# A change to a kernel

A Trainium2 kernel in raw Bass. Each change is traced through the code before it is run; then its result is given, and at the end why.

## The inputs

From the reference program:

~~~python
D_MODEL = 2048
BATCH = 1
SEQ = 256
DEPTH = 2
GRID_W = 64
CTX_LEN = 256
ROT_DIM = 64
ROPE_THETA = 10000.0
EPS = 1e-6
BLOCK_Q = 128
MLA_HEADS = 6
MLA_NOPE = 128
MLA_ROPE = ROT_DIM
MLA_V = 128
MLA_Q_RANK = 512
MLA_KV_RANK = 256
NA_HEADS = 5
NA_DIM = 128
WIN_H = 8
WIN_W = 16
DIFF_HEADS = 5
DIFF_QK = ROT_DIM
DIFF_V = 2 * DIFF_QK
MLA_W = MLA_HEADS * MLA_V
NA_W = NA_HEADS * NA_DIM
DIFF_W = DIFF_HEADS * DIFF_V
MIX = MLA_W + NA_W + DIFF_W
IN_SIZES = (MLA_Q_RANK, MLA_KV_RANK, MLA_ROPE,
            NA_W, NA_W, NA_W,
            DIFF_HEADS * 2 * DIFF_QK, DIFF_HEADS * 2 * DIFF_QK, DIFF_W,
            MIX)
IN_WIDTH = int(sum(IN_SIZES))
IN_SPLITS = tuple(int(s) for s in np.cumsum(IN_SIZES)[:-1])
kernel_name = 'hybrid_mla_natten_diff_dit'
_drawn_inputs = setup_inputs
def setup_inputs(seed: int = 0) -> dict:
    key = jax.random.key(seed)
    ks = jax.random.split(key, 20)
    def nrm(k, shape, s):
        return jax.random.normal(k, shape, jnp.float32) * s
    L, D = DEPTH, D_MODEL
    return {
        'x': nrm(ks[0], (BATCH, SEQ, D), 1.0),
        'c': nrm(ks[1], (BATCH, D), 1.0),
        'ctx': nrm(ks[2], (BATCH, CTX_LEN, D), 1.0),
        'c_ctx': nrm(ks[3], (D,), 1.0),
        'w_ada': nrm(ks[4], (L, D, 3 * D), 0.5 * D ** -0.5),
        'b_ada': nrm(ks[5], (L, 3 * D), 0.01),
        'norm_pre': 1.0 + nrm(ks[6], (L, D), 0.02),
        'norm_post': 1.0 + nrm(ks[7], (L, D), 0.02),
        'w_in': nrm(ks[8], (L, D, IN_WIDTH), D ** -0.5),
        'mla_q_norm': 1.0 + nrm(ks[9], (L, MLA_Q_RANK), 0.02),
        'mla_kv_norm': 1.0 + nrm(ks[10], (L, MLA_KV_RANK), 0.02),
        'w_uq': nrm(ks[11], (L, MLA_Q_RANK, MLA_HEADS * (MLA_NOPE + MLA_ROPE)), MLA_Q_RANK ** -0.5),
        'w_ukv': nrm(ks[12], (L, MLA_KV_RANK, MLA_HEADS * (MLA_NOPE + MLA_V)), MLA_KV_RANK ** -0.5),
        'na_rpb': nrm(ks[13], (L, NA_HEADS, 2 * WIN_H - 1, 2 * WIN_W - 1), 0.1),
        'diff_lq1': nrm(ks[14], (L, DIFF_QK), 0.1),
        'diff_lk1': nrm(ks[15], (L, DIFF_QK), 0.1),
        'diff_lq2': nrm(ks[16], (L, DIFF_QK), 0.1),
        'diff_lk2': nrm(ks[17], (L, DIFF_QK), 0.1),
        'diff_subln': 1.0 + nrm(ks[18], (L, DIFF_V), 0.02),
        'w_out': nrm(ks[19], (L, MIX, D), MIX ** -0.5),
    }
def setup_inputs(seed=0):
    import zlib
    import numpy as np
    out = dict(_drawn_inputs(seed))
    spreads = {}
    factors = {'norm_pre': 4.555,
     'norm_post': 6.424,
     'mla_q_norm': 8.0,
     'mla_kv_norm': 8.0,
     'na_rpb': 8.0,
     'diff_subln': 7.524}
    for name, (base, spread) in spreads.items():
        noise = np.random.default_rng([zlib.crc32(name.encode()), seed]).standard_normal(out[name].shape)
        drawn = base * np.exp(spread * noise) if base else spread * noise
        out[name] = __import__('jax').numpy.asarray(drawn.astype(out[name].dtype))
    for name, factor in factors.items():
        out[name] = (out[name] * factor).astype(out[name].dtype)
    return out
~~~

## The kernel

This version passes the check below. Parts that the changes do not touch are left out, as marked.

~~~python
import math
from contextlib import ExitStack
import numpy as np
import concourse.bass as bass
from concourse import mybir
F32 = mybir.dt.float32
F32R = mybir.dt.float32r
ALU = mybir.AluOpType
ACT = mybir.ActivationFunctionType
AX = mybir.AxisListType
P = 128
D = 2048
KT = D // P
CTX = 256
SEQ = 256
TOK = CTX + SEQ
LAT = slice(CTX, TOK)
LAYERS = 2
GRID_W = 64
ROT = 64
THETA = 10000.0
EPS = 1e-6
MLA_H, NA_H, DIFF_H = 6, 5, 5
HEADS = MLA_H + NA_H + DIFF_H
NOPE, ROPE = 128, 64
Q_RANK, KV_RANK = 512, 256
RPB_R, RPB_C = 15, 31
WIN_W = 16
NEG = -1.0e30
C_CQ = 0
C_CKV = Q_RANK
C_KR = C_CKV + KV_RANK
C_NA = C_KR + ROPE
C_DIFF = C_NA + 3 * NA_H * P
C_G = C_DIFF + 3 * DIFF_H * P
IN_W = C_G + HEADS * P
T_ID, T_REV, T_ROT, T_ONE = 0, 128, 256, 384
T_COS, T_SIN, T_MASK, T_SEL = 512, 768, 1024, 1088
T_W = 1090
V_C, V_PRE, V_POST, V_QN, V_KVN, V_SUB, V_N = 0, 32, 64, 96, 104, 108, 110
ADA_UNITS = 3 * D // 512
ADA_FIRST = 2 * D // 512
START_TILES = 4 * ADA_FIRST
LATE = LAYERS * ADA_UNITS - ADA_FIRST
HALVES = 8
PRE_TILES = 7
LAYER_TILES = PRE_TILES + 2 * MLA_H + 4 * NA_H + 4 * DIFF_H + KT
HEAD_TILES = 4
def tables():
# ... lines 50 to 65 left out
    t[:, T_COS:T_COS + SEQ] = np.tile(np.cos(ang), (2, 1))
    t[:, T_SIN:T_SIN + SEQ] = np.tile(np.sin(ang), (2, 1))
# ... lines 68 to 76 left out
    def __init__(self, first, i=0, per=4):
        self.n = first + per * i
        self.split = first % 2
        if first < START_TILES:
            self.raw, self.round = first % 4, first // 4 + (per // 4) * i
        else:
            self.raw, self.round = first % 2, START_TILES // 4 + (first - START_TILES) // 2 + (per // 2) * i
        self.first, self.i, self.per = first, i, per
    def ahead(self, k):
        return Tile(self.first + k, self.i, self.per)
# ... lines 87 to 101 left out
    def bank(self, key, name):
        return self.plan[key][4][name][0]
    def before(self, key, name, i=0):
        uses, _, step, _, at = self.plan[key]
        b, u, _ = at[name]
        return uses[b] + u + step[b] * i
    def filled(self, key, name, i=0):
        _, fills, _, step, at = self.plan[key]
        b, _, f = at[name]
        return fills[b] + f + 1 + step[b] * i
def head_groups(kind, L, j=0):
# ... lines 113 to 132 left out
def score_banks(kind, L):
    if kind == "diff":
        s = [("s_lat0a", 2), ("s_lat0b", 3), ("s_lat1a", 4), ("s_lat1b", 2)]
        return s + ([("s_ctxa", 3), ("s_ctxb", 4)] if L == 0 else [])
    s = [("s_lat0", 2), ("s_lat1", 3)]
    return s + ([("s_ctx", 4)] if L == 0 else [])
# ... lines 139 to 143 left out
    for L in range(LAYERS):
# ... lines 145 to 155 left out
def backbone(nc, table, x, c, ctx_in, c_ctx, w_ada, b_ada, norm_pre, norm_post, w_in, mla_q_norm, mla_kv_norm,
# ... lines 157 to 159 left out
    with stack:
        sem_names = []
        def sem(name):
            sem_names.append(name)
            return stack.enter_context(nc.semaphore(name))
        base = (nc.sbuf_base + 63) // 64 * 64
        KB = 1024
        def at(name, shape, off, dt=F32):
            return nc.alloc_sbuf_tensor_at(name, shape, dt, offset=base + off)
        Z = at("residual_mixed_out", [P, KT, TOK], 0)
# ... lines 170 to 208 left out
        tmp = at("tmp", [P, 4, TOK], off)
        lamr = at("lam_rows", [P, LAYERS * 4, DIFF_QK_], off)
        off += 8 * KB
        rs = at("rstd", [P, TOK], off)
        off += 2 * KB
        vcol = at("vec_cols", [P, V_N], off)
# ... lines 215 to 218 left out
        A = at("scale_cols", [P, LAYERS, KT, 2], off)
        off += 256
        G = at("gate_cols", [P, LAYERS, KT, 2], off)
# ... lines 222 to 249 left out
        ps = [stack.enter_context(nc.psum_tensor(f"bank{b}", [P, 512], F32)) for b in range(8)]
        spill = nc.dram_tensor("residual_spill", [P, KT, TOK], F32, kind="Internal").ap()
# ... lines 252 to 261 left out
        lam_loaded = sem("lam_loaded")
# ... lines 263 to 282 left out
        chi = sem("chi")
        hlo = sem("hlo")
        clo = sem("clo")
        cnorm = sem("cnorm")
# ... lines 287 to 307 left out
        def qcols(L):
            return slice(0, TOK) if L == 0 else LAT
        def act_halves(L):
            return (1, 0) if L == 0 else (1,)
        def mod_groups(L):
            return [(slice(0, TOK), (0, 1))] if L == 0 else [(LAT, (1,)), (slice(0, CTX), (0,))]
        mod0 = [0, KT]
        def row_groups(L):
            return (0, 1, 2) if L == 0 else (0, 1)
        def score_names(kind, L, r):
            nm = ("s_lat0", "s_lat1", "s_ctx")[r]
            return [nm + "a", nm + "b"] if kind == "diff" else [nm]
        def late_unit(kind, i=0):
            return {"pre": (0, 0, ADA_FIRST), "mla": (i + 1, 0, i + ADA_FIRST + 1), "na": (i + 4, 1, i),
                    "diff": (i + 9, 1, i + 5), "out": (i + 13, 1, i + 9)}[kind]
        block = stack.enter_context(nc.Block())
        @block.sync
        def _(sp):
            def load(t, src, dst):
                if t.first >= START_TILES + 2:
                    sp.wait_ge(lo_done, t.n - 1)
                elif t.first >= 4 or not isinstance(t.n, int):
                    sp.wait_ge(lo_done, t.n - 3)
                sp.dma_start(dst, src).then_inc(raw_loaded[t.raw], 16)
            def slot(t, c):
                return raw[:, t.raw, :].rearrange("p (k c) -> p k c", c=c)
            def w_cols(w, L, col):
                return w[L].rearrange("(k p) n -> p k n", p=P)[:, :, col]
            sp.dma_start(tab[:, :], table).then_inc(tab_loaded, 16)
            rows = [(V_C, c.rearrange("a (r p) -> (a r) p", p=P)), (V_C + 16, c_ctx.rearrange("(r p) -> r p", p=P)),
                    (V_PRE, norm_pre.rearrange("l (r p) -> (l r) p", p=P)),
                    (V_POST, norm_post.rearrange("l (r p) -> (l r) p", p=P)),
                    (V_QN, mla_q_norm.rearrange("l (r p) -> (l r) p", p=P)),
                    (V_KVN, mla_kv_norm.rearrange("l (r p) -> (l r) p", p=P)), (V_SUB, diff_subln)]
            sp.dma_start(brows[:, :], b_ada.rearrange("l (r p) -> (l r) p", p=P)).then_inc(vec_loaded, 16)
            for r0, src in rows:
                sp.dma_start(vrows[r0:r0 + src.shape[0], :], src).then_inc(vec_loaded, 16)
            sp.dma_start(xin[:, 0:2, :], ctx_in[0].rearrange("(b p) d -> p b d", p=P)).then_inc(x_loaded, 16)
            sp.dma_start(xin[:, 2:4, :], x[0].rearrange("(b p) d -> p b d", p=P)).then_inc(x_loaded, 16)
            for t in range(4):
                load(Tile(t), ada_src(w_ada, 0, t, 0), slot(Tile(t), 512))
            for L in range(LAYERS):
                for k, v in enumerate((diff_lq1, diff_lk1, diff_lq2, diff_lk2)):
                    src = bass.AP(v.tensor, L * DIFF_QK_, [[0, P], [1, DIFF_QK_]])
                    sp.dma_start(lamr[:, 4 * L + k, :], src).then_inc(lam_loaded, 16)
            for t in range(4):
                load(Tile(4 + t), ada_src(w_ada, 0, t, D), slot(Tile(4 + t), 512))
            with sp.Fori(1, ADA_FIRST // 2) as i:
                for j in range(2):
                    for t in range(4):
                        tl = Tile(4 * j + t, i, 8)
                        load(tl, ada_src(w_ada, 0, t, 512 * i + D * j), slot(tl, 512))
            for L in range(LAYERS):
                for t in range(PRE_TILES):
                    tl = Tile(first[L] + t)
                    load(tl, w_cols(w_in, L, slice(P * t, P * t + P)), slot(tl, P))
                with sp.Fori(0, MLA_H // 2) as i:
                    for j in range(2):
                        tl = Tile(mla0[L] + 2 * j, i)
                        sp.wait_ge(lo_done, tl.n - 1)
                        uq = w_uq[L].rearrange("(k p) n -> p k n", p=P)[:, :, bass.ds((2 * i + j) * (NOPE + ROPE), NOPE + ROPE)]
                        ukv = w_ukv[L].rearrange("(k p) n -> p k n", p=P)[:, :, bass.ds((2 * i + j) * 256, 256)]
                        sp.dma_start(raw[:, tl.raw, 768:1280].rearrange("p (k c) -> p k c", c=256), ukv).then_inc(ukv_loaded, 16)
                        sp.wait_ge(ukv_loaded, 16 * (L * MLA_H + j + 1) + 32 * i)
                        sp.dma_start(raw[:, tl.raw, 0:768].rearrange("p (k c) -> p k c", c=192), uq).then_inc(raw_loaded[tl.raw], 16)
                        tg = tl.ahead(1)
                        load(tg, w_cols(w_in, L, bass.ds(C_G + P * (2 * i + j), P)), slot(tg, P))
                with sp.Fori(0, NA_H) as i:
                    tl = Tile(na0[L], i)
                    for k, col in enumerate((C_NA, C_NA + NA_H * P, C_NA + 2 * NA_H * P, C_G + MLA_H * P)):
                        load(tl.ahead(k), w_cols(w_in, L, bass.ds(col + P * i, P)), slot(tl.ahead(k), P))
                    sp.wait_ge(tile_used, tl.n + 1)
                    for s in range(2):
                        src = bass.AP(na_rpb.tensor, L * NA_H * RPB_R * RPB_C + (5 - s) * RPB_C - 48 + i * (RPB_R * RPB_C),
                                      [[1, 64], [RPB_C, 6], [1, GRID_W]])
                        dst = bt[64 * s:64 * s + 64, :].rearrange("p (r c) -> p r c", c=GRID_W)
                        sp.dma_start(dst, src).then_inc(rpb_loaded, 16)
                with sp.Fori(0, DIFF_H) as i:
                    tl = Tile(diff0[L], i)
# ... lines 387 to 392 left out
            for g in range(8):
                q, blk = g // 2, g % 2
                sp.wait_ge(o_ready, g + 1)
                sp.dma_start(out[0, P * blk:P * blk + P, 512 * q:512 * q + 512],
                             oout[:, blk, 512 * q:512 * q + 512]).then_inc(stored, 16)
            sp.wait_ge(stored, 16 * 8)
        @block.gpsimd
        def _(pool):
            def load_half(unit, m):
                number, L, u = unit
                if not isinstance(number, int) or 8 * number + m >= 2:
                    pool.wait_ge(ada_added, 4 * (HALVES * number + m - 1))
                else:
                    pool.wait_ge(lo_done, START_TILES)
                src = w_ada[L].rearrange("(k p) n -> p k n", p=P)[:, 2 * m:2 * m + 2, bass.ds(512 * u, 512)]
                pool.dma_start(araw[:, m % 2, :].rearrange("p (k c) -> p k c", c=512), src).then_inc(half_loaded[m % 2], 16)
            pool.wait_ge(tab_loaded, 16)
            m = 0
            for L in range(LAYERS):
                for cols, _ in mod_groups(L):
                    for t in range(KT):
                        pool.wait_ge(hhi, m + 1)
                        nc.gpsimd.tensor_tensor(hl[:, t, cols], tmp[:, m % 4, cols], hh[:, t, cols].bitcast(F32),
                                                ALU.subtract).then_inc(hlo, 1)
                        m += 1
                if L == 0:
# ... lines 419 to 442 left out
        def _(act):
            def bank_of(key, name):
                b = banks.bank(key, name)
                return b, ps[b]
            def wait_filled(key, name, i=0):
                b = banks.bank(key, name)
                act.wait_ge(filled[b], banks.filled(key, name, i))
                return b
            def split_hi(t):
                act.wait_ge(raw_loaded[t.raw], 16 * (t.round + 1))
                if not isinstance(t.n, int) or t.n >= 2:
                    act.wait_ge(tile_used, t.n - 1)
                nc.scalar.activation(wh[:, t.split, :], raw[:, t.raw, :], ACT.Copy).then_inc(hi_done, 1)
            act.wait_ge(filled[0], banks.filled("vec", "vt"))
            nc.scalar.activation(tmp[:, 3, 0:32], ps[0][:, 0:32], ACT.Exp, scale=-1.0).then_inc(c_exp, 1)
            act.wait_ge(lam_dot, LAYERS)
            nc.scalar.activation(lexp, ldot, ACT.Exp).then_inc(lam_exp, 1)
            items = dict(xsq=0, ysq=0, root=0, mod=0, ylo=0, c=0, back=0, xnew=0)
            def squares(src, cols):
                k = items["xsq"]
                if k >= 3:
                    act.wait_ge(sq_used, k - 2)
                nc.scalar.activation(sqx[:, k % 3, cols], src, ACT.Square).then_inc(xsq_ready, 1)
                items["xsq"] = k + 1
            def take_root(cols):
                items["root"] += 1
                act.wait_ge(ms_ready, items["root"])
                nc.scalar.activation(rs[:, cols], rs[:, cols], ACT.Sqrt).then_inc(root_ready, 1)
            def modulated_hi(cols):
                for t in range(KT):
                    m = items["mod"]
                    act.wait_ge(hval, m + 1)
                    nc.scalar.activation(hh[:, t, cols], tmp[:, m % 4, cols], ACT.Copy).then_inc(hhi, 1)
                    items["mod"] = m + 1
            def new_squares(cols):
                for t in range(KT):
                    items["xnew"] += 1
                    act.wait_ge(xnew, items["xnew"])
                    squares(Z[:, t, cols], cols)
# ... lines 482 to 506 left out
            def ada_columns(number, key, name):
                act.wait_ge(ada_summed, number + 1)
                b, bank = bank_of(key, name)
                nc.scalar.activation(ada_flat[:, bass.ds(4 * number + 2 * KT, 4), :], bank[:, 0:8].rearrange("p (u s) -> p u s", s=2),
                                     ACT.Copy).then_inc(emptied[b], 1)
            def head(kind, L, i, j, tq, tg, H, D_no):
                key, s = (kind, L), str(j)
                Q = qcols(L)
                scale = {"mla": (NOPE + ROPE) ** -0.5, "na": P ** -0.5, "diff": ROT ** -0.5}[kind]
                def exps(r):
                    act.wait_ge(max_done[r], H + 1)
                    for m, name in enumerate(score_names(kind, L, r)):
                        b, bank = bank_of(key, name + s)
                        if r < 2:
                            nc.scalar.activation(probs[:, m, r, :], bank[:, :], ACT.Exp, bias=nmx[:, m, r, 0:1],
                                                 accum_out=sm[:, m, r, 0:1]).then_inc(emptied[b], 1)
                        else:
                            for t in range(2):
                                e = nc.scalar.activation(probs[:, m, r, 256 * t:256 * t + 256], bank[:, 256 * t:256 * t + 256],
                                                         ACT.Exp, bias=nmx[:, m, r, t:t + 1], accum_out=sm[:, m, r, t:t + 1])
                            e.then_inc(emptied[b], 1)
                if kind == "mla":
                    b = wait_filled(key, "qn" + s, i)
                    nc.scalar.activation(qk[:, 0, Q], ps[b][:, Q], ACT.Copy, scale=scale).then_inc(emptied[b], 1)
                    b = wait_filled(key, "qr" + s, i)
                    nc.scalar.activation(qr[0:64, Q], ps[b][0:64, Q], ACT.Copy, scale=scale).then_inc(emptied[b], 1)
                    b = wait_filled(key, "kn" + s, i)
                    nc.scalar.activation(qk[:, 1, :], ps[b][:, :], ACT.Copy).then_inc(emptied[b], 1)
                    act.wait_ge(tile_used, tq.n + 1)
                    b, bank = bank_of(key, "v" + s)
                    nc.scalar.activation(vT[:, :], bank[:, :], ACT.Copy).then_inc(emptied[b], 1)
                    if L == 0 and j == 0:
                        ada_columns(late_unit(kind, i)[0] - 1, key, "ac0")
# ... lines 540 to 542 left out
                else:
                    act.wait_ge(tile_used, tq.n + 1)
                    b, bank = bank_of(key, "q" + s)
                    nc.scalar.activation(qk[:, 0, Q], bank[:, Q], ACT.Copy, scale=scale).then_inc(emptied[b], 1)
                    split_hi(tq.ahead(2))
                    if L == 0:
                        ada_columns(late_unit(kind, i)[0] - 1, key, "ac0")
                    act.wait_ge(tile_used, tq.ahead(1).n + 1)
                    b, bank = bank_of(key, "k" + s)
                    nc.scalar.activation(qk[:, 1, :], bank[:, :], ACT.Copy).then_inc(emptied[b], 1)
                    split_hi(tq.ahead(3))
                    for r in row_groups(L):
                        exps(r)
                    act.wait_ge(tile_used, tq.ahead(2).n + 1)
                    b, bank = bank_of(key, "v" + s)
                    nc.scalar.activation(vT[:, :], bank[:, :], ACT.Copy).then_inc(emptied[b], 1)
                    split_hi(tq.ahead(4))
                for r in row_groups(L):
# ... lines 561 to 563 left out
                    else:
                        dst, src = ptc[:, :, :], ps[b][:, :].rearrange("p (k q) -> p k q", q=CTX)
                    nc.scalar.activation(dst, src, ACT.Copy).then_inc(emptied[b], 1)
                if kind == "diff":
                    b = wait_filled(key, "o" + s, i)
                    nc.scalar.activation(sq[1][:, Q], ps[b][:, Q], ACT.Square).then_inc(dsq_ready, 1)
                    act.wait_ge(emptied[6], banks.before(key, "ss" + s, i) + 1)
                    nc.scalar.activation(rs[:, Q], rs[:, Q], ACT.Sqrt).then_inc(droot_ready, 1)
                split_hi(tg.ahead(2))
                b7 = "rot" + s if kind != "na" else "o" + s
# ... lines 574 to 578 left out
            for L in range(LAYERS):
                key = ("pre", L)
                Q = qcols(L)
                def pre_tile(t):
                    tl = Tile(first[L] + t)
                    act.wait_ge(tile_used, tl.n + 1)
                    b, bank = bank_of(key, f"t{t}")
                    if t < 6:
                        cols = Q if t < 4 else slice(0, TOK)
                        dst = cqraw[:, t, cols] if t < 4 else kvraw[:, t - 4, cols]
                        squares(bank[:, cols], cols)
                        nc.scalar.activation(dst, bank[:, cols], ACT.Copy).then_inc(emptied[b], 1)
                    else:
                        nc.scalar.activation(kr[:, :], bank[:, :], ACT.Copy).then_inc(emptied[b], 1)
                    split_hi(tl.ahead(2))
                if L == 0:
# ... lines 595 to 597 left out
                else:
                    pre_tile(0)
                    take_root(slice(0, CTX))
                    new_squares(slice(0, CTX))
                    pre_tile(1)
                    take_root(slice(0, CTX))
                    modulated_hi(slice(0, CTX))
                for t in range(2, PRE_TILES):
                    pre_tile(t)
                    if t not in (4, 5):
                        continue
                    nt, dsth = (4, cqh) if t == 4 else (2, kvh)
                    cols = Q if nt == 4 else slice(0, TOK)
                    take_root(cols)
                    act.wait_ge(spilled, 16 * (L + 1))
                    for u in range(nt):
                        items["c"] += 1
                        act.wait_ge(cnorm, items["c"])
                        nc.scalar.activation(dsth[:, u, cols], tmp[:, u % 2, cols], ACT.Copy).then_inc(chi, 1)
                with act.Fori(0, MLA_H // 2) as i:
                    for j in range(2):
                        tq = Tile(mla0[L] + 2 * j, i)
                        head("mla", L, i, j, tq, tq.ahead(1), HEADS * L + j + 2 * i, None)
                with act.Fori(0, NA_H) as i:
                    tq = Tile(na0[L], i)
                    head("na", L, i, 0, tq, tq.ahead(3), HEADS * L + MLA_H + i, None)
                with act.Fori(0, DIFF_H) as i:
                    tq = Tile(diff0[L], i)
                    head("diff", L, i, 0, tq, tq.ahead(3), HEADS * L + MLA_H + NA_H + i, DIFF_H * L + i)
                act.wait_ge(filled[7], banks.filled(("diff", L), "o0", DIFF_H - 1))
                act.dma_start(xback[:, :, :], spill[:, :, LAT]).then_inc(back, 16)
                act.wait_ge(tile_used, out0[L])
                for t in range(KT):
                    if t == KT - 2:
                        act.wait_ge(emptied[7], banks.before(("diff", L), "o0", DIFF_H - 2) + 1)
                    if t == KT - 1:
                        act.wait_ge(emptied[7], banks.before(("diff", L), "o0", DIFF_H - 1) + 1)
                    nc.scalar.activation(hh[:, t, Q], Z[:, t, Q], ACT.Copy).then_inc(yhi, 1)
                act.wait_ge(consts_ready, 2 + L)
                def out_tile(i, k, ahead):
# ... lines 638 to 670 left out
            for g in range(8):
                q, blk = g // 2, g % 2
                b = wait_filled("final", f"o{g}")
                nc.scalar.activation(oout[:, blk, 512 * q:512 * q + 512], ps[b][:, :], ACT.Copy).then_inc(o_ready, 1)
        @block.vector
        def _(dve):
            links = [0]
            step = dict(i=0, per=0, k=0)
            def link(ins):
                step["k"] += 1
                ins.then_inc(dve_chain, 1)
                dve.wait_ge(dve_chain, links[0] + step["k"] + step["per"] * step["i"])
            def begin(i=0, per=0):
                step.update(i=i, per=per, k=0)
            def end(trips=1):
                if step["per"]:
                    assert step["k"] == step["per"], ("links of a step", step["k"])
                links[0] += step["k"] * trips
            def bank_of(key, name):
                b = banks.bank(key, name)
                return b, ps[b]
            def wait_filled(key, name, i=0):
                b = banks.bank(key, name)
                dve.wait_ge(filled[b], banks.filled(key, name, i))
                return b
            def wait_emptied(key, name, i=0):
                b = banks.bank(key, name)
                dve.wait_ge(emptied[b], banks.before(key, name, i) + 1)
            def split_lo(t):
                dve.wait_ge(hi_done, t.n + 1)
                nc.vector.tensor_tensor(wl[:, t.split, :], raw[:, t.raw, :], wh[:, t.split, :].bitcast(F32),
                                        ALU.subtract).then_inc(lo_done, 1)
            begin()
            link(nc.vector.memset(cst[:, :].bitcast(F32), 0.0))
# ... lines 705 to 709 left out
            nc.vector.tensor_copy(bcol[:, :], ps[b][:, P:P + LAYERS * 3 * KT])
            nc.vector.tensor_copy(vcol[:, :], ps[b][:, 0:V_N]).then_inc(emptied[b], 1)
            csv = cst[:, 0:4 * KT].rearrange("p (k e) -> p k e", e=4)
            for s in range(2):
# ... lines 714 to 716 left out
            last.then_inc(c_ready, 1)
            dve.wait_ge(lam_loaded, 16 * 4 * LAYERS)
            for L in range(LAYERS):
                for t in range(2):
# ... lines 721 to 729 left out
            n = dict(root=0, mod=0, c=0, ysq=0, xsq=KT)
            def rstd(src, width, cols, emptied_bank=None, uses=0):
                nc.vector.tensor_scalar(rs[:, cols], src, 1.0 / width, EPS, ALU.mult, ALU.add).then_inc(ms_ready, 1)
                n["root"] += 1
                dve.wait_ge(root_ready, n["root"])
                if emptied_bank is None:
                    link(nc.vector.reciprocal(rs[:, cols], rs[:, cols]))
                else:
                    nc.vector.reciprocal(rs[:, cols], rs[:, cols]).then_inc(emptied[emptied_bank], 1)
                    dve.wait_ge(emptied[emptied_bank], uses)
            def rstd_of(key, name, width, cols):
                b = banks.bank(key, name)
                rstd(ps[b][:, cols], width, cols, b, banks.before(key, name) + 1)
            def ada_step(i):
                for j in range(2):
                    for t in range(4):
                        split_lo(Tile(4 * j + t, i, 8).ahead(2))
                    b = wait_filled("ada", f"col{j}", i)
                    nc.vector.tensor_copy(ada[:, 0, bass.ds(4 * i + KT * j, 4), :],
                                          ps[b][:, 0:8].rearrange("p (u s) -> p u s", s=2)).then_inc(emptied[b], 1)
# ... lines 750 to 758 left out
            def add_bias(L, c0, c1):
                link(nc.vector.tensor_tensor(ada[:, L, c0:c1, :], ada[:, L, c0:c1, :],
                                             bcol[:, 3 * KT * L + c0:3 * KT * L + c1, None].to_broadcast([P, c1 - c0, 2]), ALU.add))
            def scale_columns(L):
                pre = vcol[:, V_PRE + KT * L:V_PRE + KT * L + KT]
                for s in range(2):
                    last = nc.vector.scalar_tensor_tensor(out=A[:, L, :, s], in0=ada[:, L, KT:2 * KT, s], scalar=1.0, in1=pre,
                                                          op0=ALU.add, op1=ALU.mult)
                return last
            def gate_columns(L):
                post = vcol[:, V_POST + KT * L:V_POST + KT * L + KT]
                for s in range(2):
                    last = nc.vector.tensor_tensor(G[:, L, :, s], ada[:, L, 2 * KT:3 * KT, s], post, ALU.mult)
                return last
# ... lines 773 to 783 left out
            def add_halves(unit, h0, h1):
                number = unit[0]
                for h in range(h0, h1):
                    dve.wait_ge(half_loaded[h % 2], 16 * (4 * number + h // 2 + 1))
                    for kk in range(2):
                        k = 2 * h + kk
                        w = araw[:, h % 2, 512 * kk:512 * kk + 512]
                        for s in range(2):
                            c_k = scol[:, KT * s + k:KT * s + k + 1]
                            if k == 0:
                                if s == 0 and not (isinstance(number, int) and number == 0):
                                    dve.wait_ge(ada_summed, number)
                                nc.vector.tensor_scalar(aacc[:, s, :], w, c_k, None, ALU.mult).then_inc(ada_added, 1)
                            else:
                                dve.wait_ge(ada_added, 32 * number + 2 * k + s - 1)
                                nc.vector.scalar_tensor_tensor(out=aacc[:, s, :], in0=w, scalar=c_k, in1=aacc[:, s, :],
                                                               op0=ALU.mult, op1=ALU.add).then_inc(ada_added, 1)
            def modulate(L, cols, halves):
                for t in range(KT):
                    m = n["mod"]
                    v = tmp[:, m % 4, :]
                    if m >= 4:
                        dve.wait_ge(hlo, m - 3)
                    link(nc.vector.tensor_tensor(v[:, cols], Z[:, t, cols], rs[:, cols], ALU.mult))
                    for a in halves:
                        e = stream[a]
                        last = nc.vector.tensor_scalar(v[:, half[a]], v[:, half[a]], A[:, L, t, e:e + 1], ada[:, L, t, e:e + 1],
                                                       ALU.mult, ALU.add)
                    last.then_inc(hval, 1)
                    n["mod"] = m + 1
            def new_residual(cols, part):
                dve.wait_ge(back, 16 * part)
                for t in range(KT):
                    link(nc.vector.tensor_tensor(Z[:, t, cols], Z[:, t, cols], rs[:, cols], ALU.mult))
                    nc.vector.tensor_tensor(Z[:, t, cols], Z[:, t, cols], xback[:, t, :], ALU.add).then_inc(xnew, 1)
            def rope(key, name, i, bufs, rows):
                b = wait_filled(key, name, i)
                nb = bufs.shape[1]
                src = ps[b][rows, 0:256 * nb].rearrange("p (a t) -> p a t", a=nb)
                t = tmp[rows, 0, 0:256 * nb].rearrange("p (a t) -> p a t", a=nb)
                cs, sn = (v[rows, None, :].to_broadcast([src.shape[0], nb, SEQ]) for v in (cos, sin))
                nc.vector.tensor_tensor(t, src, sn, ALU.mult).then_inc(emptied[b], 1)
                link(nc.vector.tensor_tensor(bufs, bufs, cs, ALU.mult))
                dve.wait_ge(emptied[b], banks.before(key, name, i) + 1)
                nc.vector.tensor_tensor(bufs, bufs, t, ALU.add).then_inc(roped, 1)
            def head(kind, L, i, j, tq, tg, H, y_at, D_no):
                key, s = (kind, L), str(j)
                Q = qcols(L)
                steps = SPREAD[kind][j]
                def late_ada(a):
                    if L == 0:
                        h0 = sum(sum(v) for v in SPREAD[kind][:j]) + sum(steps[:a])
                        add_halves(late_unit(kind, i), h0, h0 + steps[a])
                def values():
                    b = wait_filled(key, "vn" + s, i)
                    nc.vector.tensor_copy(vN[:, :, :], ps[b][:, :].rearrange("p (k d) -> p k d", d=P)).then_inc(emptied[b], 1)
                def maxima(r):
                    for m, name in enumerate(score_names(kind, L, r)):
                        b = wait_filled(key, name + s, i)
                        if r < 2:
                            last = nc.vector.tensor_reduce(nmx[:, m, r, 0:1], ps[b][:, :], AX.X, ALU.max, negate=True)
                        else:
                            last = nc.vector.tensor_reduce(nmx[:, m, r, :], ps[b][:, :].rearrange("p (q k) -> p q k", q=2),
                                                           AX.X, ALU.max, negate=True)
                    last.then_inc(max_done[r], 1)
# ... lines 849 to 887 left out
                if kind == "diff":
                    b = wait_filled(key, "ss" + s, i)
                    nc.vector.tensor_scalar(rs[:, Q], ps[b][:, Q], 1.0 / P, EPS, ALU.mult, ALU.add).then_inc(emptied[b], 1)
                late_ada(3)
                split_lo(tg.ahead(2))
# ... lines 893 to 900 left out
                if kind == "diff":
                    b, bank = bank_of(key, "o" + s)
                    nc.vector.scalar_tensor_tensor(out=y, in0=bank[:, Q], scalar=subc[:, L:L + 1], in1=gs[:, Q],
                                                   op0=ALU.mult, op1=ALU.mult).then_inc(emptied[b], 1)
                else:
                    b = wait_filled(key, "o" + s, i)
                    nc.vector.tensor_tensor(y, ps[b][:, Q], gs[:, Q], ALU.mult).then_inc(emptied[b], 1)
            for L in range(LAYERS):
                key = ("pre", L)
                Q = qcols(L)
                begin()
                def ahead(t):
                    split_lo(Tile(first[L] + t + 2))
                def compressed(name, nt, raws, dsth, dstl, v0):
                    cols = Q if name == "ssq" else slice(0, TOK)
                    n["xsq"] += nt
                    dve.wait_ge(sq_used, n["xsq"])
                    rstd_of(key, name, P * nt, cols)
                    for t in range(nt):
                        nc.vector.scalar_tensor_tensor(out=tmp[:, t % 2, cols], in0=raws[:, t, cols], scalar=vcol[:, v0 + t:v0 + t + 1],
                                                       in1=rs[:, cols], op0=ALU.mult, op1=ALU.mult).then_inc(cnorm, 1)
                        n["c"] += 1
                        dve.wait_ge(chi, n["c"])
                        nc.vector.tensor_tensor(dstl[:, t, cols], tmp[:, t % 2, cols], dsth[:, t, cols].bitcast(F32), ALU.subtract).then_inc(clo, 1)
                if L == 0:
                    modulate(0, slice(0, TOK), (0, 1))
                    ahead(0)
                    ahead(1)
                else:
                    ahead(0)
                    rstd_of(("post", 0), "ssy", D, slice(0, CTX))
                    new_residual(slice(0, CTX), 2)
                    ahead(1)
                    n["xsq"] += KT + 1
                    dve.wait_ge(sq_used, n["xsq"])
                    n["xsq"] -= 1
                    rstd_of(key, "ssx1", D, slice(0, CTX))
                    modulate(1, slice(0, CTX), (0,))
                for t in range(2, PRE_TILES):
                    ahead(t)
                    if L == 0 and t < 2 + HALVES // 2:
                        add_halves(late_unit("pre"), 2 * (t - 2), 2 * (t - 1))
                    if t == 4:
                        compressed("ssq", 4, cqraw, cqh, cql, V_QN + 4 * L)
                    elif t == 5:
                        compressed("sskv", 2, kvraw, kvh, kvl, V_KVN + 2 * L)
                rope(key, "rot", 0, kr[0:64, None, LAT], slice(0, 64))
                dve.wait_ge(roped, ropes * L + 1)
                end()
                i_links = LINKS[("mla", L)]
                with dve.Fori(0, MLA_H // 2) as i:
                    begin(i, i_links)
                    for j in range(2):
                        tq = Tile(mla0[L] + 2 * j, i)
                        head("mla", L, i, j, tq, tq.ahead(1), HEADS * L + j + 2 * i, bass.ds(2 * i + j, 1), None)
                end(MLA_H // 2)
                with dve.Fori(0, NA_H) as i:
                    begin(i, LINKS[("na", L)])
                    tq = Tile(na0[L], i)
                    head("na", L, i, 0, tq, tq.ahead(3), HEADS * L + MLA_H + i, bass.ds(MLA_H + i, 1), None)
                end(NA_H)
                if L == 0:
                    begin()
                    dve.wait_ge(emptied[5], banks.before(("na", 0), "ac0", 0) + 1)
                    add_bias(0, 2 * KT, 3 * KT)
                    gate_columns(0).then_inc(consts_ready, 1)
                    end()
# ... lines 968 to 972 left out
                for t in range(KT):
                    dve.wait_ge(yhi, L * KT + t + 1)
                    nc.vector.tensor_tensor(hl[:, t, Q], Z[:, t, Q], hh[:, t, Q].bitcast(F32), ALU.subtract).then_inc(ylo, 1)
                def out_tile(i, k, ahead):
                    dve.wait_ge(ysq_ready, n["ysq"] + 4 * i + k + 1)
                    if isinstance(i, int) and i == 0 and k == 0:
                        nc.vector.tensor_copy(acc[:, Q], sq[0][:, Q]).then_inc(acc_ready, 1)
                    else:
                        dve.wait_ge(acc_ready, n["ysq"] + 4 * i + k)
                        nc.vector.tensor_tensor(acc[:, Q], acc[:, Q], sq[k % 2][:, Q], ALU.add).then_inc(acc_ready, 1)
                    if ahead:
                        split_lo(Tile(out0[L] + k, i).ahead(2))
# ... lines 985 to 1017 left out
        def _(pe):
            def claim(key, name, i=0):
                b = banks.bank(key, name)
                u = banks.before(key, name, i)
                if not isinstance(u, int) or u > 0:
                    pe.wait_ge(emptied[b], u)
                return b, ps[b]
            def wait_emptied(key, name, i=0):
                b = banks.bank(key, name)
                pe.wait_ge(emptied[b], banks.before(key, name, i) + 1)
            def mm3(out_ap, w, slot_, c0, cols_w, xh, xl, k, tok, start, stop):
                a, b = wh[:, slot_, c0:c0 + cols_w], wl[:, slot_, c0:c0 + cols_w]
                nc.tensor.matmul(out_ap, a, xh[:, k, tok], start=start, stop=False)
                nc.tensor.matmul(out_ap, a, xl[:, k, tok], start=False, stop=False)
                return nc.tensor.matmul(out_ap, b, xh[:, k, tok], start=False, stop=stop)
            def project(bank, t, tok, k0=0, k1=KT):
                for k in range(k0, k1):
                    last = mm3(bank[:, tok], None, t.split, P * k, P, hh, hl, k, tok, k == 0, k == KT - 1)
                return last
# ... lines 1037 to 1042 left out
            def add_squares(bank, cols, first_one, last_one):
                k = items["xsq"]
                pe.wait_ge(xsq_ready, k + 1)
                nc.tensor.matmul(bank[:, cols], ones, sqx[:, k % 3, cols], start=first_one, stop=last_one).then_inc(sq_used, 1)
                items["xsq"] = k + 1
            def turn_tokens(d):
                b, bank = claim("x", f"x{d}")
                for blk in range(4):
                    last = nc.tensor.transpose(bank[:, P * blk:P * blk + P], xin[:, blk, P * d:P * d + P], ident)
                last.then_inc(filled[b], 1)
# ... lines 1053 to 1074 left out
            def add_token_squares(d0):
                for d in (d0, d0 + 1):
                    add_squares(ps[banks.bank("sumx", "ssx0")], slice(0, TOK), d == 0, d == KT - 1)
# ... lines 1078 to 1083 left out
            def sum_unit(number, key, name, i=0):
                pe.wait_ge(ada_added, 32 * number + 32)
                _, bank = claim(key, name, i)
                for u in range(4):
                    for s in range(2):
                        last = nc.tensor.matmul(bank[:, 2 * u + s:2 * u + s + 1], aacc[:, s, P * u:P * u + P], ones[:, 0:1],
                                                start=True, stop=True)
                last.then_inc(ada_summed, 1)
            def head(kind, L, i, j, tq, tg, H, NA_no, rope_no, D_no):
                key, s = (kind, L), str(j)
                Q = qcols(L)
# ... lines 1095 to 1120 left out
                def gate(k0, k1):
                    if k0 == 0:
                        pe.wait_ge(lo_done, tg.n + 1)
                        claim(key, "g" + s, i)
                    last = project(ps[banks.bank(key, "g" + s)], tg, Q, k0, k1)
                    if k1 == KT:
                        last.then_inc(tile_used, 1)
                def turn_values():
                    wait_emptied(key, "v" + s, i)
                    b, bank = claim(key, "vn" + s, i)
                    for kt in range(4):
                        last = nc.tensor.transpose(bank[:, P * kt:P * kt + P], vT[:, P * kt:P * kt + P], ident)
                    last.then_inc(filled[b], 1)
# ... lines 1134 to 1182 left out
                else:
                    project(vbank, tv, allt, 14 if kind == "diff" else 12, KT).then_inc(tile_used, 1)
                    gate(0, 4)
                    turn_values()
# ... lines 1187 to 1221 left out
            for L in range(LAYERS):
                key = ("pre", L)
                Q = qcols(L)
                allt = slice(0, TOK)
                def pre_tile(t):
                    tl = Tile(first[L] + t)
                    pe.wait_ge(lo_done, tl.n + 1)
                    b, bank = claim(key, f"t{t}")
                    tok = Q if t < 4 else allt
                    if t == 0 or (L == 1 and t == 4):
                        for k in range(KT):
                            pe.wait_ge(hlo, (KT * L if t == 0 else 2 * KT) + k + 1)
                            last = project(bank, tl, tok, k, k + 1)
                    elif L == 1 and t == 1:
                        _, sbank = claim(key, "ssx1")
                        for k in range(KT):
                            last = project(bank, tl, tok, k, k + 1)
                            if k == KT - 1:
                                last.then_inc(tile_used, 1)
                            if k == 0:
                                sums(0)
                            add_squares(sbank, slice(0, CTX), k == 0, k == KT - 1)
                    elif t == PRE_TILES - 1:
                        project(bank, tl, tok, 0, 4)
                        sums(t - 1)
                        last = project(bank, tl, tok, 4, KT)
                    else:
                        last = project(bank, tl, tok)
                    if not (L == 1 and t == 1):
                        last.then_inc(tile_used, 1)
                        if 0 < t < PRE_TILES - 1:
                            sums(t - 1)
                def sums(t):
                    if t < 6:
                        name = "ssq" if t < 4 else "sskv"
                        if t in (0, 4):
                            claim(key, name)
                        add_squares(ps[banks.bank(key, name)], Q if t < 4 else allt, t in (0, 4), t in (3, 5))
                if L == 1:
                    b, bank = claim(key, "ssx0")
                    for k in range(KT):
                        add_squares(bank, LAT, k == 0, k == KT - 1)
                for t in range(PRE_TILES):
                    pre_tile(t)
                wait_emptied(key, "t6")
                b, bank = claim(key, "rot")
                nc.tensor.matmul(bank[:, 0:256], rotm[0:64, :], kr[0:64, LAT], start=True, stop=True).then_inc(filled[b], 1)
                pe.wait_ge(clo, 6 * L + 4)
                with pe.Fori(0, MLA_H // 2) as i:
                    for j in range(2):
# ... lines 1272 to 1279 left out
                def out_tile(i, k):
                    tl = Tile(out0[L] + k, i)
                    pe.wait_ge(lo_done, tl.n + 1)
                    b, bank = claim(("out", L), f"y{k}", i)
                    if isinstance(i, int) and k == 0:
                        for kk in range(KT):
                            pe.wait_ge(ylo, L * KT + kk + 1)
                            last = project(bank, tl, Q, kk, kk + 1)
                    else:
                        last = project(bank, tl, Q)
                    last.then_inc(tile_used, 1)
# ... lines 1291 to 1304 left out
            for g in range(8):
                q, blk = g // 2, g % 2
                b, bank = claim("final", f"o{g}")
                pe.wait_ge(xnew, 2 * KT * (LAYERS - 1) + 4 * q + 4)
                for dd in range(4):
                    t0 = CTX + P * blk
                    last = nc.tensor.transpose(bank[:, P * dd:P * dd + P], Z[:, 4 * q + dd, t0:t0 + P], ident)
                last.then_inc(filled[b], 1)
DIFF_QK_ = ROT
SPREAD = {"mla": ((2, 0, 0, 2), (2, 0, 0, 2)), "na": ((4, 0, 0, 4),), "diff": ((4, 0, 2, 2),)}
LINKS = {("mla", 0): 14, ("mla", 1): 12, ("na", 0): 6, ("na", 1): 5, ("diff", 0): 14, ("diff", 1): 11}
def ada_src(w_ada, L, quarter, col):
    v = w_ada[L].rearrange("(k p) n -> p k n", p=P)
    return v[:, 4 * quarter:4 * quarter + 4, bass.ds(col, 512)] if not isinstance(col, int) else v[:, 4 * quarter:4 * quarter + 4, col:col + 512]
_INS = ["x", "c", "ctx", "c_ctx", "w_ada", "b_ada", "norm_pre", "norm_post", "w_in", "mla_q_norm", "mla_kv_norm",
        "w_uq", "w_ukv", "na_rpb", "diff_lq1", "diff_lk1", "diff_lq2", "diff_lk2", "diff_subln", "w_out"]
_OUTS = [((1, SEQ, D), "float32")]
def kernel(**inputs):
# ... lines 1323 to 1328 left out
    args = [nc.dram_tensor("in_table_dram", (P, T_W), _mybir.dt.float32, kind="ExternalInput").ap()]
    for name in _INS:
        a = _np.ascontiguousarray(inputs[name])
        arrays[f"in_{name}_dram"] = a
        args.append(nc.dram_tensor(f"in_{name}_dram", a.shape, _mybir.dt.from_np(a.dtype), kind="ExternalInput").ap())
    for i, (shape, dtype) in enumerate(_OUTS):
        dt = _mybir.dt.from_np(_np.dtype(dtype))
        args.append(nc.dram_tensor(f"out_{i}_dram", shape, dt, kind="ExternalOutput").ap())
# ... lines 1337 to 1341 left out
~~~

## The check

Each version is built for the chip and then run in the instruction-level simulator with its race detector on. The run must end, and the outputs must be finite and agree with the reference within bounds. A version can fail by a data race, a semaphore race, a deadlock, NaN or inf, wrong values, a read of memory that it has not written, or a refusal by the build. The simulator fills memory that was never written with NaN and refuses most reads of bytes that still belong to an earlier tile.

## Change 1, to the kernel above

~~~diff
--- before.py
+++ after.py
@@ -342,14 +342,14 @@
             sp.dma_start(brows[:, :], b_ada.rearrange("l (r p) -> (l r) p", p=P)).then_inc(vec_loaded, 16)
             for r0, src in rows:
                 sp.dma_start(vrows[r0:r0 + src.shape[0], :], src).then_inc(vec_loaded, 16)
+            for L in range(LAYERS):
+                for k, v in enumerate((diff_lq1, diff_lk1, diff_lq2, diff_lk2)):
+                    src = bass.AP(v.tensor, L * DIFF_QK_, [[0, P], [1, DIFF_QK_]])
+                    sp.dma_start(lamr[:, 4 * L + k, :], src).then_inc(lam_loaded, 16)
             sp.dma_start(xin[:, 0:2, :], ctx_in[0].rearrange("(b p) d -> p b d", p=P)).then_inc(x_loaded, 16)
             sp.dma_start(xin[:, 2:4, :], x[0].rearrange("(b p) d -> p b d", p=P)).then_inc(x_loaded, 16)
             for t in range(4):
                 load(Tile(t), ada_src(w_ada, 0, t, 0), slot(Tile(t), 512))
-            for L in range(LAYERS):
-                for k, v in enumerate((diff_lq1, diff_lk1, diff_lq2, diff_lk2)):
-                    src = bass.AP(v.tensor, L * DIFF_QK_, [[0, P], [1, DIFF_QK_]])
-                    sp.dma_start(lamr[:, 4 * L + k, :], src).then_inc(lam_loaded, 16)
             for t in range(4):
                 load(Tile(4 + t), ada_src(w_ada, 0, t, D), slot(Tile(4 + t), 512))
             with sp.Fori(1, ADA_FIRST // 2) as i:
@@ -613,7 +613,7 @@
                     for u in range(nt):
                         items["c"] += 1
                         act.wait_ge(cnorm, items["c"])
-                        nc.scalar.activation(dsth[:, u, cols], tmp[:, u % 2, cols], ACT.Copy).then_inc(chi, 1)
+                        nc.scalar.activation(dsth[:, u, cols], tmp[:, u, cols], ACT.Copy).then_inc(chi, 1)
                 with act.Fori(0, MLA_H // 2) as i:
                     for j in range(2):
                         tq = Tile(mla0[L] + 2 * j, i)
@@ -916,12 +916,15 @@
                     n["xsq"] += nt
                     dve.wait_ge(sq_used, n["xsq"])
                     rstd_of(key, name, P * nt, cols)
-                    for t in range(nt):
-                        nc.vector.scalar_tensor_tensor(out=tmp[:, t % 2, cols], in0=raws[:, t, cols], scalar=vcol[:, v0 + t:v0 + t + 1],
-                                                       in1=rs[:, cols], op0=ALU.mult, op1=ALU.mult).then_inc(cnorm, 1)
-                        n["c"] += 1
-                        dve.wait_ge(chi, n["c"])
-                        nc.vector.tensor_tensor(dstl[:, t, cols], tmp[:, t % 2, cols], dsth[:, t, cols].bitcast(F32), ALU.subtract).then_inc(clo, 1)
+                    for t in range(nt + 1):
+                        if t < nt:
+                            nc.vector.scalar_tensor_tensor(out=tmp[:, t, cols], in0=raws[:, t, cols], scalar=vcol[:, v0 + t:v0 + t + 1],
+                                                           in1=rs[:, cols], op0=ALU.mult, op1=ALU.mult).then_inc(cnorm, 1)
+                        if t:
+                            n["c"] += 1
+                            dve.wait_ge(chi, n["c"])
+                            nc.vector.tensor_tensor(dstl[:, t - 1, cols], tmp[:, t - 1, cols], dsth[:, t - 1, cols].bitcast(F32),
+                                                    ALU.subtract).then_inc(clo, 1)
                 if L == 0:
                     modulate(0, slice(0, TOK), (0, 1))
                     ahead(0)
@@ -938,14 +941,16 @@
                     modulate(1, slice(0, CTX), (0,))
                 for t in range(2, PRE_TILES):
                     ahead(t)
-                    if L == 0 and t < 2 + HALVES // 2:
-                        add_halves(late_unit("pre"), 2 * (t - 2), 2 * (t - 1))
+                    if L == 0 and t < 4:
+                        add_halves(late_unit("pre"), 3 * (t - 2), 3 * (t - 1))
                     if t == 4:
                         compressed("ssq", 4, cqraw, cqh, cql, V_QN + 4 * L)
                     elif t == 5:
                         compressed("sskv", 2, kvraw, kvh, kvl, V_KVN + 2 * L)
                 rope(key, "rot", 0, kr[0:64, None, LAT], slice(0, 64))
                 dve.wait_ge(roped, ropes * L + 1)
+                if L == 0:
+                    add_halves(late_unit("pre"), 6, HALVES)
                 end()
                 i_links = LINKS[("mla", L)]
                 with dve.Fori(0, MLA_H // 2) as i:
@@ -1242,9 +1247,9 @@
                                 sums(0)
                             add_squares(sbank, slice(0, CTX), k == 0, k == KT - 1)
                     elif t == PRE_TILES - 1:
-                        project(bank, tl, tok, 0, 4)
+                        project(bank, tl, tok, 0, 10)
                         sums(t - 1)
-                        last = project(bank, tl, tok, 4, KT)
+                        last = project(bank, tl, tok, 10, KT)
                     else:
                         last = project(bank, tl, tok)
                     if not (L == 1 and t == 1):
~~~

### Trace

1. The diff, in order.
 - SP: the eight `lamr` loads (`lam_loaded`) move ahead of the `xin` loads and `Tile(0..3)`.
 - ACT: the compressed copy reads `tmp[:, u, cols]` instead of `u % 2`, with u up to 3 (`cnorm`, `chi`).
 - DVE `compressed`: the loop is skewed by one over `tmp[:, 0..3]`, with `cnorm`, `chi`, `clo`.
 - DVE: `add_halves` of the first late unit is split 3+3+2 instead of 2+2+2+2, with the last two after `rope` (`araw`, `aacc`, `ada_added`, `half_loaded`).
 - PE: the tile 6 projection is cut at k=10 instead of 4, around `sums(5)`.

2. Moved loads: is a wait jumped? `lamr` shares its offset with `tmp`, [P, 8, 64] fp32 being 2 KiB, that is `tmp[:, 0, :]`. The moved DMAs crossed the two `xin` DMAs and `load(Tile(0..3))`. For these tiles `t.first` is under 4 and `t.n` is an int, so `load` issues no wait. No wait stood between the old place and the new one. The one early writer of `tmp` printed is `tmp[:, 3, 0:32]`, bytes 6144 up, outside `lamr`. DVE waits `lam_loaded, 16 * 4 * LAYERS` = 128, the full total of eight DMAs, so partial counts cannot satisfy it. The Trainium skill's DMA page says only the full increment shows landed data, and this total meets that.

3. The skewed loop, nt=4, L=0. t=0: STT into tmp0, `cnorm` 1. t=1: STT into tmp1, `cnorm` 2, `n["c"]`=1, wait `chi` 1, subtract tmp0. t=2: tmp2, `cnorm` 3, wait `chi` 2, subtract tmp1. t=3: tmp3, `cnorm` 4, wait `chi` 3, subtract tmp2. t=4: no STT, wait `chi` 4, subtract tmp3. ACT waits `cnorm` 1..4 and copies tmp0..tmp3 into `dsth[:, 0..3]`. DVE reads the same slot and the same `dsth` index. nt=2 continues with `cnorm` 5, 6 and `chi` 5, 6. Each call adds nt to `n["c"]`, as ACT adds nt to `items["c"]`.

4. Does the subtract see its own engine's STT? `chi` t follows ACT's copy of slot t-1, which follows `cnorm` t from the STT of slot t-1. `cnorm` comes from DVE alone, a strict FIFO, so count t cannot come from a later STT first. The write is complete before both reads. An extra STT in flight changes none of this: it targets the next slot.

5. Can the STT of tmp2 or tmp3 hit a pending read by the modulation? At L=0, m=12..15 sit in slots 0..3, and DVE itself waited only up to `hlo` 12 (m=15, `m - 3`). So slots 2 and 3 may still be read by Pool at m=14 and 15. `compressed` first waits `sq_used, n["xsq"]` = 16+4 = 20. On PE, sums(0) to sums(3) come after pre_tile(0), which waits `hlo` 1..16 one k at a time. Matmuls run in program order, so `sq_used` 20 implies `hlo` 16, and Pool's last read is over. ACT's copies come before, since Pool waits `hhi`.

6. The same at L=1. The second group of 16 modulates CTX columns, with `hlo` up to 48, while ssq uses `cols` = LAT. PE tile 4 waits `hlo` 33..48 before its projections; sums(3) follows that projection in pre_tile(4). The count waited covers sums(3): `+= KT + 1`, `-= 1`, then `+= 4` counts all four ssq matmuls and the sixteen of ssx1. The LAT group of 16 was forced earlier by tile 0 (`hlo` 17..32). So all four slots are free in all columns. The sskv pass uses slots 0 and 1 over all of TOK, again after those waits and after `chi` 4 of the ssq pass, whose last subtract is ahead of it on DVE.

7. Next users of the slots and of `rs`. `rope` writes `tmp[rows, 0, ...]` after the sskv subtracts on DVE, and ACT's reads are over by the `chi` waits. `rs` is rewritten by the next `rstd` only after the last subtract, which waited for `chi`, which follows the last STT. `dsth[u]` versus `raws[u]`: ACT writes after STT u has read. STT u+1 is now issued earlier than before, so `raws[u+1]` is read sooner, not later. Addresses of `cqraw` and `cqh` are left out; the shift in order only advances the reads of `raws`.

8. `add_halves`: t=2 gives halves 0 to 2, t=3 gives 3 to 5, the tail gives 6 and 7. All eight once, in order, so `ada_added` reaches 12, 24, 32. For the first tail operation, k=12 and s=0, the wait is 2*12+0-1 = 23, already met. number is the int 0, so no `ada_summed` wait arises. `half_loaded` for h=6 is slot 0, 16*4 = 64; for h=7 slot 1, 64.

9. Does the delay deadlock with Pool? Half m waits `ada_added` 4*(m-1): m=2 needs 4, m=6 needs 20, m=7 needs 24. At t=2, half 2 needs only half 0, which DVE finishes first in the same call. After t=3 the count is 24, so half 7 can load. Next is number 1, m=0, needing 28, met at half 6. Before compressed ssq at t=4 the old schedule also stood at 24, so ACT's `spilled` wait there sees the same count. Pool's lines 419 to 442 and the spill issue are left out.

10. Between t=5 and the end of `rope`, does anything need 28 or 32? `rope` waits for `filled` of "rot"; PE issues it right after tile 6 and `wait_emptied` "t6", with no `ada_added` wait in the printed pre part. `sum_unit` waits for 32 under an mla head: ACT takes `ada_columns(late_unit(kind, i)[0] - 1, key, "ac0")` there, number 0 at i=0. PE reaches its mla loop after issuing the rot matmul, so DVE reaches the tail. Splits for tiles 7 and 8 were done at t=5 and t=6.

11. Chain counts: `add_halves` contains no `link`, and the pre section has `per` 0, so `end()` adds the same `k`. `LINKS` needs no change.

12. PE cut: k=0..9, then sums(5), then 10..15 cover all sixteen, start at 0 and stop at 15. sums(5) waits for ACT's square of tile 5, which depends on `tile_used` of tile 5, already incremented, and on `sq_used`. DVE's sskv waits for sums(5), and tile 6's `lo_done` came at t=4, before that. The sum goes into bank "sskv", claimed at sums(4), already open beside the tile 6 bank in both orders.

13. New operands keep their engines, dtypes and shapes: `tmp[:, 3, cols]` is inside [P, 4, TOK]. The riskiest new access is the STT into `tmp[:, 2:4]` against Pool's last subtract; it is closed by `dve.wait_ge(sq_used, n["xsq"])` through PE's `hlo` waits. No fault was found, so a pass is forecast, with the hidden Pool lines the remaining doubt.

Verdict before the run: it passes the check (chance of passing: 90 in 100).

### Result

The version failed with a data race.

~~~text
RaceCondition: Single-core race (core 0)
WRITE(tmp_81) without proper synchronization with prior op READ(tmp_81) which is DVE instruction #164, but this WRITE is only synchronized with DVE instructions through #163.
Prior Instruction I-3038 : DVE TensorTensor wait:S[chi]>=5 out=[dt.float32r@ckv_lo_74_set:[[1024, 128], [1, 512]]] in=[dt.float32@tmp_81_set:[[2048, 128], [1, 512]], dt.float32@ckv_hi_61_set:[[1024, 128], [1, 512]]] op=AluOpType.subtract  update:S[clo]++1
Current Instruction I-3044 : DVE TensorTensor wait:S[bank_filled7]>=1 out=[dt.float32@tmp_81_set:[[2048, 64], [1, 256]]] in=[dt.float32@bank7_set:[[512, 64], [1, 256]], dt.float32@tables_62_set+768:[[1090, 64], [1, 256]]] op=AluOpType.mult  update:S[bank_emptied7]++1
~~~

## Trying a fix

The WRITE is `rope`'s `src` times `sn` into `tmp[rows, 0, ...]` (`bank_filled7`); the READ, DVE #164, is the sskv subtract of slot 0 (`chi` >= 5). The skew issues STT 0, STT 1, subtract 0, subtract 1. `chi` 6 follows `cnorm` 6 from STT 1, #163, now ahead of subtract 0; before, STT 1 followed that subtract, so `chi` 6 covered it. Step 7 took DVE issue order for completion. `rope` needs the completed `clo` count: six subtracts per layer, so `6 * L + 6`, awaited before its first write, in both layers. That keeps the skew. The ssq-to-sskv reuse of slots is closed by `ms_ready` and `root_ready` in `rstd`; after `rope`, its `link` covers both subtracts.

~~~diff
--- before.py
+++ after.py
@@ -948,4 +948,5 @@
                     elif t == 5:
                         compressed("sskv", 2, kvraw, kvh, kvl, V_KVN + 2 * L)
+                dve.wait_ge(clo, 6 * L + 6)
                 rope(key, "rot", 0, kr[0:64, None, LAT], slice(0, 64))
                 dve.wait_ge(roped, ropes * L + 1)
~~~

`clo` reaches 6 and 12 only when the last sskv subtract is complete, so `rope` may overwrite slot 0. All counted increments are issued earlier on DVE and need nothing behind the wait, so no deadlock arises, and no chain count changes. The moved `add_halves` keeps its counts and comes after the `link`. The remaining risk is a fault in a later stretch or a left-out line that the first race hid; that risk looks small. Chance of passing: 91 in 100.

The patched version passed the check.

The pass confirms that the reported race is gone and no check fails; it was not run on a chip. The wait cures the fault and keeps the skew. "`rope` needs the completed `clo` count" asks slightly too much: the write touches slot 0 alone, so `6 * L + 5` covers its reader. The sixth adds a little order: subtract 1 need not be complete before `rope`'s first write. The printed lines show no other place to mend.

## Why change 1 failed

The rule comes from the message: on DVE an earlier access by the same engine counts as ordered only once a semaphore chain or an explicit drain covers its completion. `rope`'s own wait on "rot" gives no such chain here, since the splits its PE predecessors wait for come before the sskv subtracts, and ACT's copy of tile 6, which PE also awaits, stands behind a copy that waited for `cnorm` 6, so it proves no more than STT 1.

Chip harm is unclear: the Trainium skill's Vector engine page measures stale same-engine read-after-write, cured there by one intervening DVE op. Here the hazard is a write after a read, with subtract 1 and a `split_lo` issued between the two.

The trace in hindsight. Step 7 went wrong: "`rope` writes `tmp[rows, 0, ...]` after the sskv subtracts on DVE, and ACT's reads are over by the `chi` waits." It checked ACT's reads of the slot for completion, but not DVE's own. Asking what the last `chi` wait proves about each subtract would have shown the gap. The kernel's `link` helper and its explicit `ada_added` waits also show that DVE orders its own dependent instructions by semaphore.

Step 6 used the same argument for sskv's writes to slots 0 and 1 ("whose last subtract is ahead of it on DVE"). That conclusion holds by the waits, not by the issue order: ssq subtracts 0 and 1 precede STT2 and STT3, covered in layer 0 by `chi` 3 and 4, and the `root_ready` wait in `rstd` covers them again.

Step 4's finding, that the subtract sees its STT, stands, as do the counts of steps 8 and 11.

To carry over. When a loop is skewed so that the next producer is issued before the current consumer, recheck which earlier same-engine reads each remaining wait still proves complete, up to the next writer of the buffer outside the loop.
